# A change to a kernel

A Trainium2 kernel in raw Bass. Each change is traced through the code before it is run; then its result is given, and at the end why.

## The inputs

From the reference program:

~~~python
D_MODEL = 1024
BATCH = 1
SEQ = 512
DEPTH = 1
SSD_HEADS = 8
SSD_HEAD_DIM = 64
SSD_D = SSD_HEADS * SSD_HEAD_DIM
SSD_GROUPS = 2
SSD_STATE = 128
SSD_CONV = 4
SSD_CHUNK = 128
SSD_CONV_DIM = SSD_D + 2 * SSD_GROUPS * SSD_STATE
SSD_COLS = SSD_D + SSD_CONV_DIM + SSD_HEADS
RWKV_HEADS = 8
RWKV_HEAD_DIM = 64
RWKV_D = RWKV_HEADS * RWKV_HEAD_DIM
DECAY_LORA = 64
AAA_LORA = 64
GATE_LORA = 128
RWKV_COLS = 3 * RWKV_D + DECAY_LORA + AAA_LORA + GATE_LORA
RWKV_GN_EPS = 64e-5
D_MIX = SSD_D + RWKV_D
D_IN = SSD_COLS + RWKV_COLS
D_FF = 2816
FFN_CONV = 3
NORM_EPS = 1e-6
D_BRANCH = 512
N_BRANCHES = 3
EPS = 1e-6
GMLP_CHUNK = 128
GMLP_GROUPS = 4
GMLP_GDIM = D_BRANCH // GMLP_GROUPS
GLA_HEADS = 4
GLA_DK = D_BRANCH // 2 // GLA_HEADS
GLA_DV = D_BRANCH // GLA_HEADS
GLA_GATE_RANK = 16
GLA_GATE_TAU = 16.0
GLA_CHUNK = 64
DSA_HEADS = 4
DSA_HDIM = D_BRANCH // DSA_HEADS
DSA_IDX_HEADS = 4
DSA_IDX_DIM = 64
DSA_QBLOCK = 128
DSA_TOPK_MAX = 256
N_BUCKETS = 32
N_GROUPS = 4
def setup_inputs(seed=0):
    out = dict(first_inputs(seed))
    for name, value in second_inputs(seed + 1).items():
        if name != "x":
            out[name + "_2"] = value
    return out
def setup_inputs(seed=0):
    import zlib
    import numpy as np
    out = dict(_drawn_inputs(seed))
    spreads = {}
    factors = {'ssd_conv_b': 2.832,
     'rwkv_w2': 8.0,
     'rwkv_a0': 3.484,
     'rwkv_k_k': 3.451,
     'rwkv_ln_w': 3.072,
     'rwkv_ln_b': 6.892,
     'ffn_conv_b': 3.131,
     'b_mod_2': 4.463,
     'g_norm1_2': 3.131,
     'g_norm2_2': 3.572,
     'gmlp_ln_g_2': 8.0,
     'gmlp_ln_b_2': 27.74,
     'gmlp_b_s_2': 7.537,
     'gla_w_gate2_2': 4.394,
     'gla_b_gate_2': 8.0,
     'gla_norm_g_2': 8.0,
     'dsa_qnorm_g_2': 8.0,
     'dsa_knorm_g_2': 8.0,
     'rel_bias_2': 7.124,
     'b_branch_gate_2': 8.0,
     'b_group_2': 33.08,
     'b_router_2': 37.333}
    for name, (base, spread) in spreads.items():
        noise = np.random.default_rng([zlib.crc32(name.encode()), seed]).standard_normal(out[name].shape)
        drawn = base * np.exp(spread * noise) if base else spread * noise
        out[name] = __import__('jax').numpy.asarray(drawn.astype(out[name].dtype))
    for name, factor in factors.items():
        out[name] = (out[name] * factor).astype(out[name].dtype)
    return out
~~~

## The kernel

This version passes the check below. Parts that the changes do not touch are left out, as marked.

~~~python
from contextlib import ExitStack
import numpy as np
import concourse.bass as bass
from concourse import mybir
F32 = mybir.dt.float32
F32R = mybir.dt.float32r
I32 = mybir.dt.int32
ALU = mybir.AluOpType
ACT = mybir.ActivationFunctionType
AX = mybir.AxisListType
T = 512
P = 128
NT = T // P
# ... lines 14 to 25 left out
CH = 64
NC = T // CH
EXP_HALF = 0.6065306597126334
# ... lines 29 to 33 left out
XS, BM, CM, DT, WA, GL, RR, KK_, VV, ZZ, N_PROJ = 0, 4, 6, 8, 9, 10, 11, 15, 19, 23, 28
# ... lines 35 to 45 left out
SMALL, N_SMALL = layout(
# ... lines 47 to 57 left out
def build(nc, units, fixed, x, skew, out):
    ctx = ExitStack()
    with ctx:
# ... lines 61 to 64 left out
        xn = ctx.enter_context(nc.sbuf_tensor("normed", [P, KT, T], F32))
        xn_at = nc.sbuf_base - 4 * KT * T
        tiny = ctx.enter_context(nc.sbuf_tensor("tiny", [P, 1024], F32))
        n_arena = 30176
        arena = ctx.enter_context(nc.sbuf_tensor("arena", [P, n_arena], F32))
# ... lines 70 to 72 left out
        def sem(name):
            if name not in sems:
                sems[name] = ctx.enter_context(nc.semaphore(name))
            return sems[name]
        def C(name, rows=P, a=0, b=None):
            o, w = CONSTS[name]
            return fix[0:rows, C0 + o + a:C0 + o + (w if b is None else b)]
        def S(name, j=0, n=1, rows=P):
            o, _ = SMALL[name]
            return fix[0:rows, S0 + o + j:S0 + o + j + n]
# ... lines 83 to 85 left out
        def A(off, n=T, r0=0, r1=P):
            assert off + n <= n_arena, (off, n, n_arena)
            return arena[r0:r1, off:off + n]
        def four(ap):
            return ap.rearrange("p (a b) -> p a b", a=4)
        def rep4(ap):
            return ap.unsqueeze(1).to_broadcast([ap.shape[0], 4, ap.shape[1]])
# ... lines 93 to 95 left out
        place = {}
        def bank_of(what, k=0):
            return place[what, k][0]
        def filled(eng, what, k=0, it=None):
            b, n, per = place[what, k]
            eng.wait_ge(full[b], n + 1 if it is None else it * per + (n + 1))
        def emptied(eng, what, k=0, it=None):
            b, n, per = place[what, k]
            eng.wait_ge(free[b], n + 1 if it is None else it * per + (n + 1))
        def freed(what, k=0):
            return free[place[what, k][0]]
# ... lines 107 to 109 left out
            def link(self, ins):
                self.n += 1
                ins.then_inc(self.sem, 1)
                self.eng.wait_ge(self.sem, self.n if self.it is None else self.it * self.per + self.n)
# ... lines 114 to 139 left out
        PROJ = 0
        YM = N_PROJ * PADW
        WK = YM + 8 * T
        def proj(t, r0=0, r1=P, shift=0):
            return A(PROJ + t * PADW + 3 - shift, T, r0, r1)
# ... lines 145 to 151 left out
        CONV = WK + 8192
        y1 = Tiles("y1", KT, YM, None, WK + 6144)
        w_out1 = Weights("w_out1", WK + 2048)
        s_XD, s_XS2, s_BT, s_SI, s_GT, s_HB, s_CE = [
# ... lines 156 to 172 stand in the diff
        MOD_COLS = 256
        F_UB, F_CB, F_ACC, F_ACT, F_CMB, F_IN, F_W = 0, 2064, 4112, 8208, 12304, 20496, 24592
# ... lines 175 to 223 left out
        v_rs = tiny[:, T:2 * T]
        sm_o = [0]
        smalls = ctx.enter_context(nc.sbuf_tensor("smalls", [P, N_SMALLS], F32))
        def small(n, rows=P):
            o = sm_o[0]
            sm_o[0] += n
            assert sm_o[0] <= N_SMALLS
            return smalls[0:rows, o:o + n]
# ... lines 232 to 238 stand in the diff
        mod = small(48)
        gmod = small(KT)
        qg = small(1)
# ... lines 242 to 268 left out
        PSB = [ps[:, b, :] for b in range(8)]
        @block.tensor
        def _(pe):
            chunk = [0]
            def mm(o, l, r, start=True, stop=True):
                return nc.tensor.matmul(o, l, r, start=start, stop=stop)
            def tr(o, i):
                k = i.shape[0]
                return nc.tensor.transpose(o, i, C("ident", k, 0, k))
            def open_(what, k, b, it=None, per=0):
                if used[b]:
                    pe.wait_ge(free[b], used[b] if it is None else it * per + used[b])
                place[what, k] = (b, used[b], per)
                used[b] += 1
                return PSB[b]
            def close(last, what, k=0):
                last.then_inc(full[place[what, k][0]], 1)
# ... lines 286 to 290 left out
            def norm_sum(what, srcs, ones, ready, b=4):
                o = open_(what, 0, b)
                for k, src in enumerate(srcs):
                    pe.wait_ge(*ready(k))
                    last = mm(o, ones, src, k == 0, k == len(srcs) - 1)
                close(last, what)
# ... lines 297 to 382 left out
            def prepare(m, step, b):
                c = slice(m * P, (m + 1) * P)
                if step == 1:
                    pe.wait_ge(sem("tanh_ready"), 1)
                    close(mm(open_("a_low", m, b), M("wa2", CH, P)[:, c], proj(WA, CH, P)), "a_low", m)
# ... lines 388 to 396 stand in the diff
            close(last, "chunk_decay")
# ... lines 398 to 400 left out
            for h in range(8):
# ... lines 402 to 406 left out
                rows = o[e * CH:(e + 1) * CH, :]
# ... lines 408 to 416 left out
                else:
# ... lines 418 to 541 stand in the diff
            pe.wait_ge(sem("sg_ready"), 1)
# ... lines 543 to 873 left out
        def _(act):
            n_rstd = [0]
            def f(o, i, func, **kw):
                return nc.scalar.activation(o, i, func, **kw)
            def rstd():
                n_rstd[0] += 1
                act.wait_ge(sem("variance_inverted"), n_rstd[0])
                f(v_rs, v_tmp, ACT.Sqrt).then_inc(sem("rstd_ready"), 1)
# ... lines 882 to 898 left out
            def evac(what, k, o, i=None, func=ACT.Copy, **kw):
                filled(act, what, k)
                f(o, PSB[bank_of(what, k)] if i is None else i, func, **kw).then_inc(freed(what, k), 1)
# ... lines 902 to 911 left out
            f(csil[:, :], S("c", 0, KT), ACT.Silu).then_inc(sem("csil_ready"), 1)
            act.wait_ge(sem("pads_zeroed"), 1)
            for t in range(N_PROJ):
                evac("proj", t, proj(t))
                if 10 <= t < 18:
                    act.wait_ge(sem("conv_ready"), t - 9)
                    f(proj(XS + t - 10), proj(XS + t - 10), ACT.Silu).then_inc(sem("xbc_ready"), 1)
                if t == 18:
                    f(expA[:, :], S("a_log"), ACT.Exp).then_inc(sem("exp_a_ready"), 1)
                    act.wait_ge(sem("dt_abs_ready"), 1)
                    f(ym(4, 0, 8), ym(3, 0, 8), ACT.Exp, scale=-1.0).then_inc(sem("dt_exp_ready"), 1)
                if t == 20:
                    act.wait_ge(sem("to_end_ready"), 1)
                    f(ym(3, 0, 8), ym(3, 0, 8), ACT.Exp).then_inc(sem("to_end_exp_ready"), 1)
            act.wait_ge(sem("mixed"), 2)
            f(A(TW, T, 0, CH), proj(WA, 0, CH), ACT.Tanh).then_inc(sem("tanh_ready"), 1)
            f(proj(GL), proj(GL), ACT.Sigmoid).then_inc(sem("sigmoid_ready"), 1)
            for i in range(2):
                evac("b_tm", i, A(s_BT + i * T))
# ... lines 931 to 946 stand in the diff
                filled(act, "cs_row", h)
                f(xn[:, h, :], PSB[bank_of("cs_row", h)], ACT.Exp).then_inc(sem("row_decay_ready"), 1)
            for h in range(8):
# ... lines 950 to 956 stand in the diff
                f(proj(ZZ + m), proj(ZZ + m), ACT.Silu).then_inc(sem("z_ready"), 1)
            for g in range(2):
                rstd()
            act.wait_ge(sem("ssd_out_ready"), 4)
# ... lines 961 to 994 stand in the diff
            act.wait_ge(sem("head_inverted"), 1)
            f(head_rs, head_rs, ACT.Sqrt).then_inc(sem("head_rs_ready"), 1)
            for k in range(KT):
                evac("mix", k, xn[:, k, :])
# ... lines 999 to 1002 left out
            def silu_gates(j, phase, sub, it=None):
                for i in range(4):
# ... lines 1005 to 1008 left out
                    f(A(F_UB + i * PADW + 3), PSB[i], ACT.Copy).then_inc(freed("ffn_up", k), 1)
# ... lines 1010 to 1179 left out
        def _(dve):
# ... lines 1181 to 1183 left out
            n_rstd = [0]
            def tt(o, a, b, op):
                return V.tensor_tensor(o, a, b, op)
            def ts(o, a, s1, s2=None, op0=ALU.mult, op1=None):
                return V.tensor_scalar(o, a, s1, s2, op0) if op1 is None else V.tensor_scalar(o, a, s1, s2, op0, op1)
            def stt(o, a, s1, b, op0, op1):
                return V.scalar_tensor_tensor(o, a, s1, b, op0, op1)
            def invert_variance(what, scale, add, op1=ALU.add, k=0):
                n_rstd[0] += 1
                filled(dve, what, k)
                V.tensor_scalar(v_tmp, PSB[bank_of(what, k)], scale, add, ALU.mult, op1).then_inc(freed(what, k), 1)
                emptied(dve, what, k)
                V.reciprocal(v_tmp, v_tmp).then_inc(sem("variance_inverted"), 1)
            def rstd(what, scale, add, op1=ALU.add, k=0):
                invert_variance(what, scale, add, op1, k)
                dve.wait_ge(sem("rstd_ready"), n_rstd[0])
            n_hi = [0]
            def scaled_parts(tiles, gain, ready, shift=None):
                for k in range(KT + 2):
                    if k < KT:
                        stt(tiles.raw(k), res[:, k, :], gain(k), v_rs, ALU.mult, ALU.mult).then_inc(sem("scaled"), 1)
                    if k >= 2:
# ... lines 1206 to 1208 left out
                        if shift is None:
                            tt(tiles.lo(j), raw, hi, ALU.subtract).then_inc(sem(ready), 1)
                        else:
                            stt(tiles.lo(j), raw, shift(j), hi, ALU.add, ALU.subtract).then_inc(sem(ready), 1)
                n_hi[0] += KT
            def split(tiles, k, ready):
                link(V.tensor_copy(tiles.hi(k), tiles.raw(k)))
                tt(tiles.lo(k), tiles.raw(k), tiles.hi(k).bitcast(F32), ALU.subtract).then_inc(sem(ready), 1)
# ... lines 1217 to 1228 left out
            pv = A(PROJ, N_PROJ * PADW).rearrange("p (t c) -> p t c", c=PADW)
            V.memset(pv[:, :, 0:3], 0.0).then_inc(sem("pads_zeroed"), 1)
            dve.wait_ge(sem("params_loaded"), 16)
# ... lines 1232 to 1237 stand in the diff
                link(ts(buf, proj(t), S("conv_w", 3 * 8 + t), S("conv_b", t), ALU.mult, ALU.add))
                link(stt(buf, proj(t, shift=1), S("conv_w", 2 * 8 + t), buf, ALU.mult, ALU.add))
                link(stt(buf, proj(t, shift=2), S("conv_w", 1 * 8 + t), buf, ALU.mult, ALU.add))
                link(stt(buf, proj(t, shift=3), S("conv_w", t), buf, ALU.mult, ALU.add))
                V.tensor_copy(proj(t), buf).then_inc(sem("conv_ready"), 1)
# ... lines 1243 to 1247 left out
            for i, t in enumerate([WA, GL] + list(range(RR, RR + 12))):
# ... lines 1249 to 1251 left out
                stt(proj(t), buf, S("mu", i), proj(t), ALU.mult, ALU.add).then_inc(sem("mixed"), 1)
# ... lines 1253 to 1299 left out
            def log_decays(h):
# ... lines 1301 to 1304 left out
                for t in range(NT):
                    c = slice(t * P, (t + 1) * P)
                    last = ts(A(s_HB + (h % 2) * T)[:, c], row[:, c], d3[:, 1, t, h:h + 1], 0.0, ALU.subtract, ALU.min)
                last.then_inc(freed("cs_row", h), 1)
            V.tensor_reduce(sel4[:, :], C("ident")[:, 0::32], AX.X, ALU.add).then_inc(sem("sel_ready"), 1)
# ... lines 1310 to 1340 stand in the diff
                if h + 1 < 8:
# ... lines 1342 to 1357 left out
            for g in range(2):
                rstd(f"sum_ssd{g}", 1.0 / 256, 1e-6)
                for i in range(2):
# ... lines 1361 to 1439 stand in the diff
            dve.wait_ge(sem("mod_added"), 1)
            link(stt(gm2, mod[:, 32:40], 1.0, S("g2", 0, KT), ALU.add, ALU.mult))
# ... lines 1442 to 1448 stand in the diff
            ts(head_rs, PSB[bank_of("head_squares")][:, 0:32], 1.0 / CH, 64e-5, ALU.mult, ALU.add).then_inc(freed("head_squares"), 1)
            emptied(dve, "head_squares")
            V.reciprocal(head_rs, head_rs).then_inc(sem("head_inverted"), 1)
            for m in range(4):
                y = ew(m)
                filled(dve, "y_rs", m)
                stt(y, y, S("ln_w", m), PSB[bank_of("y_rs", m)], ALU.mult, ALU.mult).then_inc(freed("y_rs", m), 1)
# ... lines 1456 to 1466 left out
            def add_normed(src, gain):
                for k in range(KT + 1):
                    if k < KT:
                        stt(src(k), src(k), S(gain, k), v_rs, ALU.mult, ALU.mult).then_inc(sem("term_ready"), 1)
# ... lines 1471 to 1573 left out
            def merge_level(lv):
                mask = C("ident" if lv == 0 else f"level{lv - 1}").bitcast(mybir.dt.int32)
# ... lines 1576 to 1579 left out
            def level_logs(lv):
                hw = 1 << (lv - 1)
                v4 = lambda a: a.rearrange("p (b u h) -> p b u h", u=2, h=hw)
# ... lines 1583 to 1587 left out
            for lv in range(1, 8):
                hw = 1 << (lv - 1)
                v4 = lambda a: a.rearrange("p (b u h) -> p b u h", u=2, h=hw)
# ... lines 1591 to 1740 left out
            rows = PSB[bank_of("route_t")][:, 0:256].rearrange("p (t c) -> p t c", t=NT)
# ... lines 1742 to 1748 left out
            ex, oh, sel, h1, h2 = [w.rearrange("p (t c) -> p t c", t=NT) for w in rt_w]
# ... lines 1750 to 1878 left out
        def _(pool):
# ... lines 1880 to 1886 left out
            def split_unit(weights, i, it=None):
                u, q = unit[0] + i, chunk[0] + 2 * i
                unit_loaded(u, it, 2)
                for c in range(2):
# ... lines 1891 to 1902 left out
                    nc.gpsimd.tensor_tensor(lo, raw, hi.bitcast(F32), ALU.subtract).then_inc(sem("split_ready"), 1)
# ... lines 1904 to 1916 left out
            nc.gpsimd.iota(ids_i[:, 0:4], [[P, 4]], base=0, channel_multiplier=0).then_inc(sem("ids_ready"), 1)
# ... lines 1918 to 1924 stand in the diff
            filled(pool, "ffn_down", ("last", 0, KT - 1))
# ... lines 1926 to 1945 left out
        def _(sp):
# ... lines 1947 to 2040 left out
def _prepare(i):
# ... lines 2042 to 2075 left out
    small = {
# ... lines 2077 to 2085 left out
    small = {k: _columns(v) for k, v in small.items()}
# ... lines 2087 to 2089 left out
    for k, (_, n) in SMALL.items():
# ... lines 2091 to 2111 left out
~~~

## The check

Each version is built for the chip and then run in the instruction-level simulator with its race detector on. The run must end, and the outputs must be finite and agree with the reference within bounds. A version can fail by a data race, a semaphore race, a deadlock, NaN or inf, wrong values, a read of memory that it has not written, or a refusal by the build. The simulator fills memory that was never written with NaN and refuses most reads of bytes that still belong to an earlier tile.

## Change 1, to the kernel above

~~~diff
--- before.py
+++ after.py
@@ -156,17 +156,29 @@
             WK + o for o in (0, 2048, 4096, 5120, -1024, 6656, 7680)]
         def ew(i, r0=0, r1=P):
             return A(WK + i * T, T, r0, r1)
-        e_AT, e_BH, e_KH, e_BP, e_KP = range(5, 10)
-        pr_W, pr_P, pr_INV, pr_B = [A(WK + 9216 + i * T) for i in range(4)]
-        pr_KK = ew(e_BP)
+        e_AT, e_BH, e_KH, e_BP, e_KP = range(5)
+        pr_KK, pr_W, pr_P, pr_INV, pr_B = [A(WK + 8704 + i * T) for i in range(5)]
         def tm(i):
-            return A(WK + 5120 + i * T).rearrange("p (t c) -> p t c", t=NT)
+            return A(WK + 2560 + i * T).rearrange("p (t c) -> p t c", t=NT)
         t_A, t_BP, t_KP, t_V = range(4)
-        h_buf = [[A(WK + 7168 + i * T) for i in range(4)] + [proj(ZZ + 1), proj(ZZ + 2)],
-                 [ew(i) for i in (0, 1, 2, 3, 4, e_KP)]]
-        m_AT, m_LV, m_X, m_Z, m_U, m_AW = range(6)
-        gt_all = xn[0:CH, :, :].rearrange("p a b -> p (a b)").rearrange("p (c h i) -> p c h i", c=NC, h=8)
-        h_all = A(PROJ, 4096, 0, CH).rearrange("p (c h i) -> p c h i", c=NC, h=8)
+        r_X, r_Z, r_LV, r_AT = [A(WK + 6656 + i * T) for i in range(4)]
+        r_AK, r_RB, r_RK, r_WV = [A(PROJ + 2048 + i * T) for i in range(4)]
+        r_U, r_AWA, r_AWW = [xn[:, 4 + i, :] for i in range(3)]
+        def half(ap, e):
+            return ap[:, e * 256:(e + 1) * 256]
+        def c8(ap):
+            return ap.rearrange("p (b c) -> p b c", c=CH)
+        def rep8(mask):
+            return mask.unsqueeze(1).to_broadcast([P, 8, CH])
+        k_strict, k_incl, k_level0t = [C(name, b=CH) for name in ("strict64", "incl64", "level0t")]
+        k_ident, k_level0, k_level5 = [C(name, a=CH) for name in ("strict64", "incl64", "level0t")]
+        k_level = [k_level0] + [A(WK + 11264 + i * CH, CH) for i in range(4)] + [k_level5]
+        gt_all = xn.rearrange("p a b -> p (a b)")[:, 0:2048].rearrange("p (t h i) -> p t h i", t=NT, h=8)
+        h_all = A(PROJ, 2048).rearrange("p (t h i) -> p t h i", t=NT, h=8)
+        def rows_of(i):
+            return slice(i * CH, (i + 1) * CH)
+        def chunks(ap, i):
+            return ap.rearrange("p (t i c) -> p t i c", t=NT, i=2)[:, :, i, :]
         TW = PROJ + DT * PADW
         SG = PROJ + ZZ * PADW
         mod_rows = proj(ZZ + 4)[:, 0:256]
@@ -232,7 +244,8 @@
         dec3 = small(96)
         expA = small(1)
         one_ka = small(4)
-        pls = small(16, CH)
+        pls = small(8)
+        kk_rs = small(8)
         csil = small(KT)
         sel4 = small(1)
         c_last = small(32)
@@ -388,9 +401,21 @@
                 if step == 2:
                     close(mm(open_("w_low", m, b), M("wa2", 0, CH)[:, c], A(TW, T, 0, CH)), "w_low", m)
                 if step == 3:
-                    norm_sum(f"sum_kk{m}", [pr_P], C("blk64"), lambda _: (sem("sq_kk"), m + 1), b)
+                    pe.wait_ge(sem("sq_kk"), m + 1)
+                    o = open_("kk_sums", m, b)
+                    for t in range(NT):
+                        last = mm(o[:, 2 * t:2 * t + 2], pr_P[:, t * P:(t + 1) * P], C("blk64")[:, 0::CH])
+                    close(last, "kk_sums", m)
                 if step == 4:
                     norm_sum(f"sum_bonus{m}", [pr_INV], C("blk64"), lambda _: (sem("bonus_in"), m + 1), b)
+                if step == 5:
+                    pe.wait_ge(sem("kk_rs_ready"), m + 1)
+                    o = open_("kk_rs", m, b)
+                    for t in range(NT):
+                        for e in range(2):
+                            last = mm(o[rows_of(e), t * P:(t + 1) * P], kk_rs[:, 2 * t + e:2 * t + e + 1].to_broadcast([P, CH]),
+                                      C("ident"))
+                    close(last, "kk_rs", m)
             o = open_("chunk_decay", 0, 7)
             for h in range(8):
                 last = mm(o[:, h * NT:(h + 1) * NT], C("sel16", 8, h * P, (h + 1) * P), ym(1, 0, 8)[:, P - 1::P])
@@ -418,124 +443,162 @@
                     last.then_inc(sem("ssd_head_used"), 1)
                 if h + 2 < 8:
                     cs_row(h + 2)
-                if 1 <= h < 5:
+                if 1 <= h < 6:
                     prepare(0, h, 4)
             for g in range(2):
                 norm_sum(f"sum_ssd{g}", [A(s_XD + (2 * g + i) * T) for i in range(2)], C("ones"),
                          lambda i: (sem("sq_ssd"), 2 * g + i + 1))
+            def gram(what, m, banks, l, r):
+                o = [open_((what, m), e, banks[e]) for e in range(2)]
+                for t in range(NT):
+                    for i in range(2):
+                        c = slice(t * P + i * CH, t * P + (i + 1) * CH)
+                        for e in range(2):
+                            last = mm(c8(o[e])[rows_of(i), t, :], l[rows_of(e), c], r[rows_of(e), c])
+                            if t == NT - 1 and i == 1:
+                                close(last, (what, m), e)
+            def blocks(what, m, e, b, l, r):
+                o = open_((what, m), e, b)
+                for t in range(NT):
+                    for i in range(2):
+                        q = rows_of(i)
+                        last = mm(c8(o)[q, t, :], c8(half(l, e))[q, t, :], c8(half(r, e))[q, t, :])
+                close(last, (what, m), e)
             for m in range(4):
                 pe.wait_ge(sem("pair_ready"), m + 1)
                 o = open_("last_decay", m, 0)
                 for e in range(2):
-                    r = slice(e * CH, (e + 1) * CH)
-                    last = mm(o[0:CH, e * NC:(e + 1) * NC], C("ident")[:, r], pr_P[:, CH - 1::CH])
+                    for i in range(2):
+                        last = mm(o[rows_of(i), e * NT:(e + 1) * NT], C("ident")[:, rows_of(e)],
+                                  pr_P[:, i * CH + CH - 1::P])
                 close(last, "last_decay", m)
+                gram("abT", m, (5, 6), ew(e_BH), ew(e_AT))
                 for i, src in enumerate((ew(e_AT), ew(e_BP), ew(e_KP), proj(VV + m))):
                     o = open_(("tm", m), i, 1 + i)
                     for t in range(NT):
                         last = tr(o[:, t * P:(t + 1) * P], src[:, t * P:(t + 1) * P])
                     close(last, ("tm", m), i)
-                def gram(what, e, b, l, r):
-                    o = open_((what, m), e, b)
-                    rows = slice(e * CH, (e + 1) * CH)
-                    for t in range(NT):
-                        c = slice(t * P, (t + 1) * P)
-                        last = mm(o[:, c], l[rows, c], r[rows, c])
-                    close(last, (what, m), e)
-                def units4(what, e, b, l, r):
-                    o = open_((what, m), e, b)
-                    for t in range(NT):
-                        c = slice(t * P, (t + 1) * P)
-                        last = mm(o[:, c], l[:, c], r[:, c])
-                    close(last, (what, m), e)
-                for e in range(2):
-                    gram("abT", e, 5 + e, ew(e_BH), ew(e_AT))
-                for e in range(2):
-                    gram("ab", e, 1 + e, ew(e_AT), ew(e_BH))
+                gram("ab", m, (0, 1), ew(e_AT), ew(e_BH))
+                gram("akT", m, (2, 4), ew(e_KH), ew(e_AT))
+                gram("rbT", m, (5, 6), ew(e_BH), proj(RR + m))
                 for lv in range(1, 6):
                     for e in range(2):
-                        hb = h_buf[e]
                         if lv == 1:
-                            pe.wait_ge(sem(f"level{e}_ready"), m + 1)
+                            if e == 0:
+                                pe.wait_ge(sem("blocks_ready"), m + 1)
                         else:
                             emptied(pe, (f"XU{lv - 1}", m), e)
-                        units4(f"U{lv}", e, 3 * e, hb[m_LV], hb[m_X])
+                        blocks(f"U{lv}", m, e, 3 * e, r_LV, r_X)
+                    if lv == 1:
+                        for e in range(2):
+                            emptied(pe, ("akT", m), e)
+                        emptied(pe, ("tm", m), t_V)
+                        o = open_("wv", m, 6)
+                        for t in range(NT):
+                            for e in range(2):
+                                for i in range(2):
+                                    q = rows_of(i)
+                                    last = mm(c8(o)[q, 4 * e + t, :], c8(r_AK)[q, 4 * e + t, :], tm(t_V)[q, t, rows_of(e)])
+                        close(last, "wv", m)
                     if lv < 5:
                         modulation(8 + 4 * m + lv - 1)
+                    else:
+                        gram("rkT", m, (2, 5), ew(e_KH), proj(RR + m))
                     for e in range(2):
-                        hb = h_buf[e]
                         emptied(pe, (f"U{lv}", m), e)
-                        units4(f"ZU{lv}", e, 3 * e + 1, hb[m_U], hb[m_Z])
+                        blocks(f"ZU{lv}", m, e, 3 * e + 1, r_U, r_Z)
                         if lv < 5:
-                            units4(f"XU{lv}", e, 3 * e + 2, hb[m_Z], hb[m_U])
+                            blocks(f"XU{lv}", m, e, 3 * e + 2, r_Z, r_U)
                     if m < 3:
                         prepare(m + 1, lv, 6)
                 for e in range(2):
-                    gram("akT", e, 3 * e, ew(e_KH), ew(e_AT))
-                    gram("rbT", e, 3 * e + 1, ew(e_BH), proj(RR + m))
-                    gram("rkT", e, 3 * e + 2, ew(e_KH), proj(RR + m))
+                    emptied(pe, ("ZU5", m), e)
+                for what, b in (("awa", 0), ("aww", 3)):
+                    if what == "aww":
+                        emptied(pe, "wv", m)
+                    o = open_(what, m, b)
+                    for t in range(NT):
+                        for e in range(2):
+                            for i in range(2):
+                                q = rows_of(i)
+                                r = tm(t_A)[q, t, rows_of(e)] if what == "awa" else c8(r_WV)[q, 4 * e + t, :]
+                                last = mm(c8(o)[q, 4 * e + t, :], c8(r_Z)[q, 4 * e + t, :], r)
+                    close(last, what, m)
                 for e in range(2):
-                    hb, r = h_buf[e], slice(e * CH, (e + 1) * CH)
-                    emptied(pe, ("akT", m), e)
-                    o = open_(("wv", m), e, 3 * e)
+                    emptied(pe, ("rbT", m), e)
+                    emptied(pe, ("rkT", m), e)
+                emptied(pe, "awa", m)
+                o = open_("gt", m, 2)
+                for t in range(NT):
+                    for e in range(2):
+                        for i in range(2):
+                            q = rows_of(i)
+                            last = mm(c8(o)[q, 4 * e + t, :], c8(r_AWA)[q, 4 * e + t, :], tm(t_BP)[q, t, rows_of(e)])
+                close(last, "gt", m)
+                emptied(pe, "aww", m)
+                o = open_("hh", m, 5)
+                for t in range(NT):
+                    for e in range(2):
+                        for step in range(2):
+                            for i in range(2):
+                                q, b = rows_of(i), 4 * e + t
+                                l, r = ((tm(t_BP)[q, t, rows_of(e)], c8(r_AWW)[q, b, :]),
+                                        (tm(t_KP)[q, t, rows_of(e)], tm(t_V)[q, t, rows_of(e)]))[step]
+                                last = mm(c8(o)[rows_of(1 - i), b, :], l, r, step == 0, step == 1)
+                close(last, "hh", m)
+                o = open_("ry_r", m, 1)
+                for e in range(2):
+                    for i in range(2):
+                        mm(c8(o)[rows_of(i), 4 * e:4 * e + 4, :], C("ident")[:, rows_of(e)], chunks(proj(RR + m), i), True, False)
                     for t in range(NT):
-                        last = mm(o[:, t * CH:(t + 1) * CH], hb[m_X][:, t * P:(t + 1) * P], tm(t_V)[:, t, r])
-                    close(last, ("wv", m), e)
-                for e in range(2):
-                    hb = h_buf[e]
-                    emptied(pe, ("wv", m), e)
-                    units4("aw", e, 3 * e, hb[m_Z], hb[m_U])
-                for e in range(2):
-                    hb, r = h_buf[e], slice(e * CH, (e + 1) * CH)
-                    emptied(pe, ("rkT", m), e)
-                    emptied(pe, ("aw", m), e)
-                    o = open_(("ry", m), e, 3 * e + 1)
-                    for t in range(NT):
-                        c = slice(t * P, (t + 1) * P)
-                        mm(o[:, c], hb[m_AW][:, c], hb[m_AT][:, c], True, False)
-                        mm(o[CH:P, c], tm(t_V)[:, t, r], hb[m_LV][:, c], False, True)
-                        last = mm(o[0:CH, c], C("ident")[:, r], proj(RR + m)[:, c], False, True)
-                    close(last, ("ry", m), e)
-                    b = ((0, 2, 3, 5), (6, 0, 2, 3))[e]
-                    for i in range(2):
-                        q = slice(i * CH, (i + 1) * CH)
-                        a = four(hb[m_AW])
-                        og = open_(("gt", m), 2 * e + i, b[i])
-                        for t in range(NT):
-                            last = mm(og[0:CH, t * CH:(t + 1) * CH], a[q, t, 0:CH], tm(t_BP)[q, t, r])
-                        close(last, ("gt", m), 2 * e + i)
-                    for i in range(2):
-                        q = slice(i * CH, (i + 1) * CH)
-                        oh = open_(("hh", m), 2 * e + i, b[2 + i])
-                        for t in range(NT):
-                            c = slice(t * CH, (t + 1) * CH)
-                            mm(oh[0:CH, c], tm(t_BP)[q, t, r], a[q, t, CH:P], True, False)
-                            last = mm(oh[0:CH, c], tm(t_KP)[q, t, r], tm(t_V)[q, t, r], False, True)
-                        close(last, ("hh", m), 2 * e + i)
+                        for i in range(2):
+                            q, b = rows_of(i), 4 * e + t
+                            last = mm(c8(o)[q, b, :], c8(r_AWA)[q, b, :], c8(r_RB)[q, b, :], False, t == NT - 1)
+                close(last, "ry_r", m)
+                o = open_("ry_w", m, 4)
+                for t in range(NT):
+                    for e in range(2):
+                        for step in range(2):
+                            for i in range(2):
+                                q, b = rows_of(i), 4 * e + t
+                                if step == 0:
+                                    mm(c8(o)[q, b, :], c8(r_AWW)[q, b, :], c8(r_RB)[q, b, :], True, False)
+                                else:
+                                    last = mm(c8(o)[q, b, :], tm(t_V)[q, t, rows_of(e)], c8(r_RK)[q, b, :], False, True)
+                close(last, "ry_w", m)
             modulation(N_MOD)
-            for i in range(4):
-                emptied(pe, ("hh", 3), i)
+            emptied(pe, "hh", 3)
+            emptied(pe, "gt", 3)
             for cn in range(1, NC - 1):
                 if cn > 1:
                     emptied(pe, ("s", cn - 1))
                 o = open_(("s", cn), 0, 0)
+                q = rows_of(cn % 2)
                 for h in range(8):
-                    last = mm(o[0:CH, h * CH:(h + 1) * CH], gt_all[:, cn, h, :], h_all[:, cn - 1, h, :])
+                    last = mm(o[rows_of(1 - cn % 2), h * CH:(h + 1) * CH], gt_all[q, cn // 2, h, :], h_all[q, (cn - 1) // 2, h, :])
                 close(last, ("s", cn))
             emptied(pe, ("s", NC - 2))
             def sum_y(m):
+                emptied(pe, ("rwkv_y", 0), m)
                 norm_sum(f"sum_y{m}", [ew(m)], C("blk64"),
-                         lambda _: (freed("rwkv_y", m), place["rwkv_y", m][1] + 1), 4 + m % 2)
+                         lambda _: (freed(("rwkv_y", 1), m), place[("rwkv_y", 1), m][1] + 1), 4 + m % 2)
             for m in range(4):
-                o = open_("rwkv_y", m, m)
-                for e in range(2):
-                    rows = o[e * CH:(e + 1) * CH, :]
-                    ry = proj((RR, KK_)[e] + m)
-                    mm(rows, C("ident")[:, CH:P], ry, True, False)
-                    for cn in range(1, NC):
-                        c = slice(cn * CH, (cn + 1) * CH)
-                        last = mm(rows[:, c], h_all[:, cn - 1, 2 * m + e, :], ry[0:CH, c], False, cn == NC - 1)
-                close(last, "rwkv_y", m)
+                if m == 0:
+                    for j in range(4):
+                        emptied(pe, "ry_r", j)
+                        emptied(pe, "ry_w", j)
+                o = [open_(("rwkv_y", i), m, 2 * (m % 2) + i) for i in range(2)]
+                for t in range(NT):
+                    for i in range(2):
+                        q, cn = rows_of(i), 2 * t + i
+                        for e in range(2):
+                            b = 4 * e + t
+                            last = mm(c8(o[i])[rows_of(e), t, :], C("ident")[q, q], c8(proj(KK_ + m))[q, b, :], True, cn == 0)
+                            if cn:
+                                last = mm(c8(o[i])[rows_of(e), t, :], h_all[q, (cn - 1) // 2, 2 * m + e, :],
+                                          c8(proj(RR + m))[q, b, :], False, True)
+                        if t == NT - 1:
+                            close(last, ("rwkv_y", i), m)
                 if m:
                     sum_y(m - 1)
             sum_y(3)
@@ -931,16 +994,23 @@
             evac("chunk_decay", 0, c_last[:, :], PSB[bank_of("chunk_decay")][:, 0:32], ACT.Exp)
             def prepare(m, step):
                 if step == 1:
+                    if m == 0:
+                        act.wait_ge(sem("mixed"), 14)
+                    f(pr_P, proj(KK_ + m), ACT.Square, scale=S("k_k", m)).then_inc(sem("sq_kk"), 1)
+                    f(pr_KK, proj(KK_ + m), ACT.Copy, scale=S("k_k", m)).then_inc(sem("kk_scaled"), 1)
                     evac("a_low", m, pr_B, None, ACT.Sigmoid, bias=S("a0", m))
+                    emptied(act, "a_low", m)
+                    f(pr_INV, pr_B, ACT.Identity, scale=S("k_a", m), bias=one_ka[:, m:m + 1]).then_inc(sem("ka_ready"), 1)
                 if step == 2:
-                    if m:
-                        filled(act, f"sum_bonus{m - 1}")
                     evac("w_low", m, pr_W, None, ACT.Sigmoid, bias=S("w0", m))
-                if step == 3:
-                    emptied(act, "w_low", m)
-                    f(pr_W, pr_W, ACT.Exp, scale=-EXP_HALF).then_inc(sem("w_ready"), 1)
                 if step == 4:
-                    rstd()
+                    act.wait_ge(sem("kk_inverted"), m + 1)
+                    f(kk_rs, kk_rs, ACT.Sqrt).then_inc(sem("kk_rs_ready"), 1)
+                if step == 5:
+                    act.wait_ge(sem("log_sums_ready"), m + 1)
+                    filled(act, f"sum_bonus{m}")
+                    f(pr_INV, pr_P, ACT.Exp, scale=EXP_HALF).then_inc(sem("exp_pair"), 1)
+                    f(pr_P, pr_P, ACT.Exp, scale=-EXP_HALF).then_inc(sem("exp_pair"), 1)
             def mod_row(i):
                 evac("mod_rows", i, mod_rows, PSB[7][:, 0:256])
             def decay_row(h):
@@ -950,7 +1020,7 @@
                 decay_row(h)
                 emptied(act, "cs_row", h)
                 f(A(s_HB + (h % 2) * T), A(s_HB + (h % 2) * T), ACT.Exp).then_inc(sem("pair_decay_ready"), 1)
-                if 2 <= h < 6:
+                if 2 <= h < 7:
                     prepare(0, h - 1)
                 mod_row(h)
             for m in range(4):
@@ -961,34 +1031,28 @@
             act.wait_ge(sem("sigmoid_ready"), 1)
             f(A(SG), proj(GL), ACT.Copy).then_inc(sem("sg_ready"), 1)
             for m in range(4):
-                evac("last_decay", m, pls[:, :], PSB[bank_of("last_decay", m)][0:CH, 0:2 * NC])
+                evac("last_decay", m, pls, PSB[bank_of("last_decay", m)][:, 0:8])
                 for i, t in enumerate((t_A, t_BP, t_KP, t_V)):
                     evac(("tm", m), i, tm(t), four(PSB[bank_of(("tm", m), i)]))
                 for lv in range(1, 6):
                     for e in range(2):
-                        evac((f"U{lv}", m), e, h_buf[e][m_U])
+                        evac((f"U{lv}", m), e, half(r_U, e), PSB[bank_of((f"U{lv}", m), e)][:, 0:256])
+                    if lv == 1:
+                        evac("wv", m, r_WV)
                     if lv < 5:
                         mod_row(8 + 4 * m + lv - 1)
                     if m < 3:
                         prepare(m + 1, lv)
-                for e in range(2):
-                    if e == 0:
-                        filled(act, ("ZU5", m), 1)
-                        emptied(act, ("tm", m), 0)
-                    r = slice(e * CH, (e + 1) * CH)
-                    f(four(h_buf[e][m_U])[:, :, 0:CH], tm(t_A)[:, :, r], ACT.Copy)
-                for e in range(2):
-                    evac(("wv", m), e, four(h_buf[e][m_U])[:, :, CH:P],
-                         PSB[bank_of(("wv", m), e)][:, 0:256].rearrange("p (a b) -> p a b", a=4))
-                for e in range(2):
-                    evac(("aw", m), e, h_buf[e][m_AW])
-                for e in range(2):
-                    h = 2 * m + e
-                    for i in range(2):
-                        evac(("hh", m), 2 * e + i, h_all[:, i::2, h, :],
-                             PSB[bank_of(("hh", m), 2 * e + i)][0:CH, 0:256].rearrange("p (c i) -> p c i", c=NT))
+                evac("awa", m, r_AWA)
+                evac("aww", m, r_AWW)
+                evac("hh", m, h_all[:, :, 2 * m:2 * m + 2, :].rearrange("p t e i -> p e t i"),
+                     PSB[bank_of("hh", m)].rearrange("p (e t i) -> p e t i", e=2, t=NT))
+                evac("ry_r", m, proj(RR + m))
+                evac("ry_w", m, proj(KK_ + m))
             for m in range(4):
-                evac("rwkv_y", m, ew(m))
+                for i in range(2):
+                    filled(act, ("rwkv_y", i), m)
+                    f(chunks(ew(m), i), c8(PSB[2 * (m % 2) + i])[:, 0:NT, :], ACT.Copy).then_inc(freed(("rwkv_y", i), m), 1)
             for m in range(4):
                 emptied(act, f"sum_y{m}")
                 f(proj(VV + m), ew(m), ACT.Square).then_inc(sem("sq_y"), 1)
@@ -1232,6 +1296,9 @@
             rstd("sum_pre_mix", 1.0 / D, 1e-6)
             scaled_parts(in1, lambda k: S("g_pre_mix", k), "xn_ready")
             dve.wait_ge(sem("fixed_loaded"), 32)
+            for name, o in [("strict64", k_strict), ("incl64", k_incl), ("level0t", k_level0t), ("ident", k_ident)] + \
+                    [(f"level{i}", k_level[i]) for i in range(6)]:
+                link(tt(o, C(name, b=CH), C(name, a=CH), ALU.add))
             for t in range(8):
                 emptied(dve, "proj", t)
                 buf = A(CONV + (t % 2) * T)
@@ -1310,31 +1377,28 @@
             link(ts(one_ka[:, :], S("k_a", 0, 4), -1.0, 1.0, ALU.mult, ALU.add))
             def prepare(m, step):
                 kt, rt, vt = proj(KK_ + m), proj(RR + m), proj(VV + m)
-                if step == 1:
-                    if m:
-                        filled(dve, ("tm", m - 1), 3)
-                    link(ts(pr_KK, kt, S("k_k", m)))
-                    tt(pr_P, pr_KK, pr_KK, ALU.mult).then_inc(sem("sq_kk"), 1)
                 if step == 2:
-                    emptied(dve, "a_low", m)
-                    link(ts(pr_INV, pr_B, S("k_a", m), one_ka[:, m:m + 1], ALU.mult, ALU.add))
+                    dve.wait_ge(sem("ka_ready"), m + 1)
                     link(tt(kt, kt, pr_INV, ALU.mult))
                     stt(pr_INV, rt, S("r_k", m), kt, ALU.mult, ALU.mult).then_inc(sem("bonus_in"), 1)
                 if step == 3:
-                    invert_variance(f"sum_kk{m}", 1.0, 1e-24, ALU.max)
+                    filled(dve, "kk_sums", m)
+                    ts(kk_rs, PSB[bank_of("kk_sums", m)][:, 0:8], 1e-24, None, ALU.max).then_inc(freed("kk_sums", m), 1)
+                    emptied(dve, "kk_sums", m)
+                    V.reciprocal(kk_rs, kk_rs).then_inc(sem("kk_inverted"), 1)
+                    emptied(dve, "w_low", m)
+                    V.tensor_tensor_scan(pr_P, C("carry64"), pr_W, 0.0, ALU.mult, ALU.add).then_inc(sem("log_sums_ready"), 1)
                 if step == 4:
-                    dve.wait_ge(sem("rstd_ready"), n_rstd[0])
-                    link(tt(pr_KK, pr_KK, v_rs, ALU.mult))
-                    link(tt(pr_B, pr_B, pr_KK, ALU.mult))
                     filled(dve, f"sum_bonus{m}")
                     tt(ym(4 + m), vt, PSB[bank_of(f"sum_bonus{m}")], ALU.mult).then_inc(freed(f"sum_bonus{m}"), 1)
                 if step == 5:
-                    dve.wait_ge(sem("w_ready"), m + 1)
-                    link(tt(pr_INV, pr_W, C("carry64"), ALU.mult))
-                    link(tt(pr_W, pr_W, pr_INV, ALU.subtract))
-                    link(V.tensor_tensor_scan(pr_P, pr_INV, pr_W, 0.0, ALU.mult, ALU.add))
+                    filled(dve, "kk_rs", m)
+                    dve.wait_ge(sem("kk_scaled"), m + 1)
+                    tt(pr_KK, pr_KK, PSB[bank_of("kk_rs", m)], ALU.mult).then_inc(freed("kk_rs", m), 1)
+                    emptied(dve, "kk_rs", m)
+                    link(tt(pr_B, pr_B, pr_KK, ALU.mult))
                 if step == 6:
-                    link(V.reciprocal(pr_INV, pr_P))
+                    dve.wait_ge(sem("exp_pair"), 2 * m + 2)
                     link(tt(rt, rt, pr_P, ALU.mult))
             log_decays(0)
             for h in range(8):
@@ -1361,79 +1425,72 @@
                     m = 2 * g + i
                     stt(ym(m), A(s_HB + m * T), S("ssd_norm", m), v_rs, ALU.mult, ALU.mult)\
                         .then_inc(sem("ssd_out_ready"), 1)
-            c8 = lambda a: a.rearrange("p (c t) -> p c t", c=NC)
-            for m in range(4):
+            ct = lambda a: a.rearrange("p (c t) -> p c t", c=NC)
+            def begin_pair(m):
                 kt, pt = proj(KK_ + m), pr_P
                 if m:
-                    filled(dve, ("hh", m - 1), 3)
+                    filled(dve, ("tm", m - 1), t_V)
+                    filled(dve, ("rkT", m - 1), 1)
                 link(stt(ew(e_AT)[:, 1:T], pr_KK[:, 1:T], -1.0, pt[:, 0:T - 1], ALU.mult, ALU.mult))
                 link(ts(ew(e_AT)[:, 0:T:CH], pr_KK[:, 0:T:CH], -1.0))
                 link(tt(ew(e_BH), pr_B, pr_INV, ALU.mult))
                 link(tt(ew(e_KH), kt, pr_INV, ALU.mult))
                 last = pt[:, CH - 1::CH].unsqueeze(2).to_broadcast([P, NC, CH])
-                link(tt(c8(ew(e_BP)), c8(ew(e_BH)), last, ALU.mult))
-                tt(c8(ew(e_KP)), c8(ew(e_KH)), last, ALU.mult).then_inc(sem("pair_ready"), 1)
+                link(tt(ct(ew(e_BP)), ct(ew(e_BH)), last, ALU.mult))
+                tt(ct(ew(e_KP)), ct(ew(e_KH)), last, ALU.mult).then_inc(sem("pair_ready"), 1)
+            def masked_gram(what, m, o, mask):
                 for e in range(2):
-                    hb = h_buf[e]
-                    filled(dve, ("abT", m), e)
-                    if e == 0:
-                        filled(dve, ("tm", m), 3)
-                    tt(four(hb[m_AT]), four(PSB[bank_of(("abT", m), e)]), rep4(C("strict64")), ALU.mult)\
-                        .then_inc(freed(("abT", m), e), 1)
+                    filled(dve, (what, m), e)
+                    tt(c8(half(o, e)), c8(PSB[bank_of((what, m), e)])[:, 0:NT, :], mask.unsqueeze(1).to_broadcast([P, NT, CH]),
+                       ALU.mult).then_inc(freed((what, m), e), 1)
+            begin_pair(0)
+            for m in range(4):
+                masked_gram("abT", m, r_AT, k_strict)
+                for e in range(2):
                     emptied(dve, ("abT", m), e)
-                    link(tt(four(hb[m_Z]), four(hb[m_AT]), rep4(C("level0")), ALU.mult))
-                    link(tt(four(hb[m_Z]), four(hb[m_Z]), rep4(C("ident")), ALU.add))
-                    filled(dve, ("ab", m), e)
-                    tt(four(hb[m_X]), four(PSB[bank_of(("ab", m), e)]), rep4(C("level0t")), ALU.mult)\
-                        .then_inc(freed(("ab", m), e), 1)
+                link(tt(c8(r_Z), c8(r_AT), rep8(k_level[0]), ALU.mult))
+                masked_gram("ab", m, r_X, k_level0t)
+                link(tt(c8(r_Z), c8(r_Z), rep8(k_ident), ALU.add))
+                for e in range(2):
                     emptied(dve, ("ab", m), e)
-                    link(tt(four(hb[m_X]), four(hb[m_X]), rep4(C("ident")), ALU.add))
-                    tt(four(hb[m_LV]), four(hb[m_AT]), rep4(C("level1")), ALU.mult).then_inc(sem(f"level{e}_ready"), 1)
+                link(tt(c8(r_X), c8(r_X), rep8(k_ident), ALU.add))
+                tt(c8(r_LV), c8(r_AT), rep8(k_level[1]), ALU.mult).then_inc(sem("blocks_ready"), 1)
+                masked_gram("akT", m, r_AK, k_strict)
+                masked_gram("rbT", m, r_RB, k_incl)
                 for lv in range(1, 6):
+                    if lv < 5:
+                        for e in range(2):
+                            filled(dve, (f"U{lv}", m), e)
+                        link(tt(c8(r_LV), c8(r_AT), rep8(k_level[lv + 1]), ALU.mult))
                     for e in range(2):
-                        hb = h_buf[e]
-                        if lv < 5:
-                            filled(dve, (f"U{lv}", m), e)
-                            tt(four(hb[m_LV]), four(hb[m_AT]), rep4(C(f"level{lv + 1}")), ALU.mult)
                         filled(dve, (f"ZU{lv}", m), e)
                         if lv < 5:
                             filled(dve, (f"XU{lv}", m), e)
-                        tt(hb[m_Z], hb[m_Z], PSB[bank_of((f"ZU{lv}", m), e)], ALU.add).then_inc(freed((f"ZU{lv}", m), e), 1)
+                        z, x = half(r_Z, e), half(r_X, e)
+                        tt(z, z, PSB[bank_of((f"ZU{lv}", m), e)][:, 0:256], ALU.add).then_inc(freed((f"ZU{lv}", m), e), 1)
                         if lv < 5:
-                            tt(hb[m_X], hb[m_X], PSB[bank_of((f"XU{lv}", m), e)], ALU.add)\
+                            tt(x, x, PSB[bank_of((f"XU{lv}", m), e)][:, 0:256], ALU.add)\
                                 .then_inc(freed((f"XU{lv}", m), e), 1)
                     if m < 3:
                         prepare(m + 1, lv)
-                for e in range(2):
-                    hb = h_buf[e]
-                    for what, dst, mask in (("akT", m_X, "strict64"), ("rbT", m_AT, "incl64"), ("rkT", m_LV, "incl64")):
-                        filled(dve, (what, m), e)
-                        tt(four(hb[dst]), four(PSB[bank_of((what, m), e)]), rep4(C(mask)), ALU.mult)\
-                            .then_inc(freed((what, m), e), 1)
+                masked_gram("rkT", m, r_RK, k_incl)
+                emptied(dve, "last_decay", m)
+                o = gt_all[:, :, 2 * m:2 * m + 2, :].rearrange("p t e i -> p e t i")
+                v4 = lambda a: a.rearrange("p (e t) i -> p e t i", e=2)
+                link(tt(o, v4(rep8(k_ident)), v4(pls.unsqueeze(2).to_broadcast([P, 8, CH])), ALU.mult))
                 if m < 3:
                     prepare(m + 1, 6)
-                filled(dve, ("ry", m), 1)
-                for e in range(2):
-                    V.tensor_copy(proj((RR, KK_)[e] + m), PSB[bank_of(("ry", m), e)]).then_inc(freed(("ry", m), e), 1)
-                for e in range(2):
-                    h = 2 * m + e
-                    emptied(dve, "last_decay", m)
-                    o = gt_all[:, :, h, :]
-                    link(tt(o, C("ident", CH, 0, CH).unsqueeze(1).to_broadcast([CH, NC, CH]),
-                            pls[:, e * NC:(e + 1) * NC].unsqueeze(2).to_broadcast([CH, NC, CH]), ALU.mult))
-                    for i in range(2):
-                        filled(dve, ("gt", m), 2 * e + i)
-                        tt(o[:, i::2, :], o[:, i::2, :],
-                           PSB[bank_of(("gt", m), 2 * e + i)][0:CH, 0:256].rearrange("p (c i) -> p c i", c=NT), ALU.add)\
-                            .then_inc(freed(("gt", m), 2 * e + i), 1)
-            for i in range(4):
-                emptied(dve, ("hh", 3), i)
+                    begin_pair(m + 1)
+                filled(dve, "gt", m)
+                tt(o, o, PSB[bank_of("gt", m)].rearrange("p (e t i) -> p e t i", e=2, t=NT), ALU.add).then_inc(freed("gt", m), 1)
+            emptied(dve, "hh", 3)
             for k in range(4):
                 split(y1, k, "y_ready")
             for cn in range(1, NC - 1):
                 filled(dve, ("s", cn))
-                o = h_all[:, cn, :, :]
-                tt(o, o, PSB[bank_of(("s", cn))][0:CH, :].rearrange("p (h i) -> p h i", h=8), ALU.add)\
+                q = rows_of(1 - cn % 2)
+                o = h_all[q, cn // 2, :, :]
+                tt(o, o, PSB[bank_of(("s", cn))][q, :].rearrange("p (h i) -> p h i", h=8), ALU.add)\
                     .then_inc(freed(("s", cn)), 1)
             dve.wait_ge(sem("mod_ready"), 1)
             tt(mod[:, :], PSB[7][:, MOD_COLS:MOD_COLS + 48], S("b_mod", 0, 48), ALU.add).then_inc(sem("mod_added"), 1)
@@ -1442,7 +1499,8 @@
             dve.wait_ge(sem("ids_ready"), 2)
             link(V.tensor_copy(ids, ids_i))
             for m in range(4):
-                emptied(dve, "rwkv_y", m)
+                for i in range(2):
+                    emptied(dve, ("rwkv_y", i), m)
                 filled(dve, f"sum_y{m}")
                 stt(ew(m), PSB[bank_of(f"sum_y{m}")], -1.0 / CH, ew(m), ALU.mult, ALU.add).then_inc(freed(f"sum_y{m}"), 1)
             filled(dve, "head_squares")
@@ -1918,7 +1976,7 @@
             nc.gpsimd.iota(ids_i[:, 4:7], [[1, 3]], base=0, channel_multiplier=0).then_inc(sem("ids_ready"), 1)
             split_units(w_in1, 14)
             unit[0] += N_MOD
-            filled(pool, ("hh", 3), 3)
+            filled(pool, "ry_w", 3)
             split_units(w_out1, 4)
             filled(pool, "mix", KT - 1)
             split_units(w_ff, 3 * NF)
~~~

### Trace

1. Hunks in diff order.
   - Layout: `ew` pair tiles move to 0..4, `pr_*` to WK+8704, `tm` to WK+2560, `r_X..r_AT` to WK+6656. `r_AK..r_WV` go to PROJ+2048, `r_U`, `r_AWA`, `r_AWW` to xn 4..6, level masks to WK+11264. `gt_all` and `h_all` use both partition halves.
   - Smalls: `pls` becomes [P,8], `kk_rs` is new.
   - PE prepare: `kk_sums`, and a step 5 `kk_rs`.
   - PE pair loop: 64-wide grams and blocks, `wv`, `awa`, `aww`, `gt`, `hh`, `ry_r`, `ry_w`; recurrence and output rewritten.
   - ACT: prepare takes over square, scale, Identity, two Exps; evacuations follow the new names.
   - DVE: mask folding, prepare, `begin_pair`, `masked_gram`, recurrence, waits.
   - Pool: waits on `ry_w` 3.

2. Arena arithmetic. `ew` 0..4 covers WK..WK+2560, `tm` ends at 4608, `r_*` covers 6656..8704, `pr_*` 8704..11264, and the four stored levels end at 11520. F_CB=2064 gives PADW 516, so WK=28*516+4096=18544 and the top is 30064, under 30176. PROJ+4096 ends before `TW` at 8*516=4128. Whether weights of the first projection use WK+11264 stands in omitted lines; no printed line places them there.

3. Are folded masks overwritten before use? Order: `strict64`, `incl64`, `level0t` fold into columns 0:64; then `ident`, `level0`, `level5` fold into the vacated halves 64:128 of those three. Each has a `link`, and sources `ident` and `level*` are never outputs. `fixed_loaded` is waited first. `merge_level` uses only `ident` and `level*`, unaffected.

4. SSD leftovers. `begin_pair(0)` writes WK..2560 over `s_XD`, which PE reads for `sum_ssd`; DVE has passed both `rstd(f"sum_ssd{g}")`. `pr_KK` at 8704 overlaps CONV's second buffer (8704..9216); ACT waits `mixed` 14, and the loop has 2+12=14 increments. `s_HB + 3*T` ends at 8704, so no overlap.

5. Prepare chain. ACT writes `pr_P`=(k·k_k)², `pr_KK`, `pr_B`, then `pr_INV` from `one_ka`, increments `ka_ready`. DVE alters `kt` only after that later ACT instruction, and ACT is a strict FIFO. PE `kk_sums`: K=channels, M=128 times, N=2, columns 2t..2t+2; DVE max and reciprocal, ACT sqrt, PE broadcast over 64 rows by `ident`. All 8 columns of `kk_rs` are written. The scan overwrites `pr_P` after `filled kk_sums`. Exp into `pr_INV` waits `filled sum_bonus`. Two `exp_pair` increments per m match `2*m+2`. exp of at most 0.607*64=38.8 stays finite.

6. Did the variance counts drift? DVE loses one `invert_variance` per m and ACT loses one `rstd()` per m, so the counts stay equal.

7. Does PE step 5 at h=5 deadlock? It needs ACT step 4 (ACT h=5), which needs DVE step 3, which needs `kk_sums` (PE h=3) and `w_low` (ACT h=3). Bank 4 then needs DVE step 4, fed by PE h=4. All producers precede. DVE's placement of the steps is omitted; with the printed old steps (DVE 1..6) no cycle shows. ACT step 5 at h=6 needs earlier PE and DVE work only.

8. Banks per pair: last_decay 0; abT 5,6; tm 1..4; ab 0,1; akT 2,4; rbT 5,6; U 0,3; ZU 1,4; XU 2,5; wv 6; rkT 2,5; awa 0, aww 3, gt 2, hh 5, ry_r 1, ry_w 4. U1 bank 0 waits ab, bank 3 waits tm 2. XU1 bank 5 waits rbT e=0, which DVE frees before its level loop. Bank 6 at lv=1: `wv` is evacuated by ACT before its `prepare`, whose `a_low` PE opens afterwards. rkT at lv=5 waits XU4. No cycle.

9. Do row tiles collide in PSUM? In `gram`, the two row tiles e use different banks. In `blocks`, row tile i writes quadrants of half i; in `hh`, half 1-i. The Trainium skill (PSUM) says different quadrants of one bank were measured clean for pairs of two different engines, and collisions between row tiles were measured within one bank × quadrant. Its tiling quotation is stricter about banks, so a small doubt remains. `rwkv_y` gives each row tile its own bank.

10. Accumulation bits. `ry_r`: for e=0 the ident matmul starts blocks 0..3 on each half, then four adds per half; e=1's start clears bits after e=0 is complete, data kept. `ry_w` and `hh` start block b, and add to b before the next block starts on those quadrants. This matches the skill's zero region rule.

11. Layout of states. Chunk cn=2t+i: `hh` writes half 1-i, index t. First step cn=1: `gt_all[64:128, 0]` with `h_all[64:128, 0]`, written by chunk 0, output half 0. cn=3: q upper, index 1, state index 1 of chunk 2, output half 0. Last cn=6: q lower, index 3, state index 2 of chunk 5, output half 1. `rwkv_y` at cn=7 reads upper, index 3, chunk 6. All agree. AWA=ZᵀA, AWW=Zᵀwv, gt=AWAᵀBP, `ry_r`=R+AWAᵀRB, `ry_w`=AWWᵀRB+VᵀRK, equal to the former halves.

12. Reuse across pairs. `begin_pair(m+1)` overwrites `ew` 0..4 after `filled tm t_V` and `filled rkT 1`, PE's last reads of those tiles. `r_Z` is rewritten after abT of m+1 filled, behind aww of m. `r_LV` is rewritten after both U halves fill. `pls` is rewritten by ACT only behind `pair_ready` m+2, after DVE's linked read. `prepare(m+1,1)` on ACT follows U1 of m, behind `blocks_ready`, hence behind DVE's reads of `pr_*`.

13. Tail. `split(y1)` writes around WK+6144..8192 after hh 3 empties; PE's reads of r_X, r_Z, r_LV are over. `ry_w` still reads `tm(t_V)` at WK+4096..4608, inside `w_out1`'s WK+2048 region; Pool waits `filled ry_w 3`, which closes it. PE waits ry_r and ry_w emptied before `rwkv_y`. `sum_y` waits both halves.

14. Operand legality. The `gt_all` view has three free dims within one partition; `kk_rs` as stationary has step 0; ACT Copy takes a [P,1] scale. The skill gives scale as a possible pointer operand. VectorE has at most one PSUM input throughout.

15. Forecast: no certain fault. The riskiest new access is Pool's `w_out1` split over `tm(t_V)`, closed by `filled(pool, "ry_w", 3)`. Residual risk lies in omitted placements, and in operand forms the builder might refuse. A pass is expected.

Verdict before the run: it passes the check (chance of passing: 76 in 100).

### Result

The version passed the check. It also gave the right result on a Trainium2 chip.

## Why change 1 passed

A near version read memory that it had not written, or went out of bounds:

~~~text
RuntimeError: Attempt to read data for sbuf tensor arena (id: 11) accessed memory that's potentially conflicting with
  - w_out1_lo_56 (line 121, 
~~~

From that version to this one:

~~~diff
--- before.py
+++ after.py
@@ -1977,5 +1977,5 @@
             split_units(w_in1, 14)
             unit[0] += N_MOD
-            filled(pool, "hh", 3)
+            filled(pool, "ry_w", 3)
             split_units(w_out1, 4)
             filled(pool, "mix", KT - 1)
~~~

The easiest place to break is the handover of the scratch area to `w_out1`, based at `WK + 2048`. `tm(t_V)` covers `WK + 4096` to `WK + 4608`. Its last reader is the `ry_w` matmul, `tm(t_V)[q, t, rows_of(e)]`, and PE now issues it after `hh` and `ry_r`.

`filled(pool, "ry_w", 3)` makes Pool wait for the increment on the last `ry_w` matmul of pair 3. By the Trainium skill (TensorE), matmuls complete in program order, so every pair read of the area is over by then.

The near version waited on `filled(pool, "hh", 3)`, which says nothing about the later `ry_w`. Pool could begin `split_units(w_out1, 4)` while PE still had `tm(t_V)` to read. The simulator refused a read of `arena` that conflicts with `w_out1_lo_56`. The printed part of the message does not name the reading instruction; likely it is a `ry_w` matmul reading `t_V`, since `ry_r` reads only `xn`, PROJ and `ident`.

In the kernel before the change, `filled(pool, ("hh", 3), 3)` was enough: the second head's `hh` was the last matmul group of the pair, after `ry`.

The deciding rule comes from the code's order of reads, and the message confirms it: the semaphore that releases reused space must follow its last reader.

The trace in hindsight. The forecast was right. Step 13 decided it: it places `tm(t_V)` at `WK + 4096` to `WK + 4608` inside the `w_out1` region and names `filled(pool, "ry_w", 3)` as the closing line. 

Step 2 rested on an inferred PADW of 516 and on unseen placements of the first projection's weights. Step 7 rested on the left-out DVE placement of the prepare steps, and step 13 on the unseen extents of `y1` and `w_out1`. The pass settles these for the checker, along with the operand forms doubted in step 14. The right result on the chip fits step 9's account of row tiles writing different quadrants of one bank; that run does not prove the rule.

To carry over. When a change reorders the matmul groups at the end of a phase and another engine then reuses the scratch area, check that its wait names the group that now reads that area last, since a wait on the formerly last group still counts correctly but releases too early.
